# A change to a kernel

A Trainium2 kernel in Tile. Each change is traced through the code before it is run; then its result is given, and at the end why.

## The inputs

From the reference program:

~~~python
D_MODEL = 1024
BATCH = 1
SEQ = 2048
DEPTH = 1
CHUNK = 64
POOL_WIDTH = D_MODEL // 2
POOL_GROUPS = 4
POOL_GROUP_DIM = POOL_WIDTH // POOL_GROUPS
POOL_WINDOWS = (2, 4, 8, 16)
CONV_WIDTH = D_MODEL // 2
CONV_K = 31
D_FF = 4 * D_MODEL
IN_COLS = POOL_WIDTH + 2 * CONV_WIDTH + 2 * D_MODEL
EPS = 1e-6
kernel_name = "hybrid_pool_conformer_conv_gated_block"
_drawn_inputs = setup_inputs
def setup_inputs(seed: int = 0) -> dict:
    key = jax.random.key(seed)
    ks = jax.random.split(key, 20)
    L, D = DEPTH, D_MODEL
    nrm = lambda k, shape, fan_in: jax.random.normal(k, shape, jnp.float32) * (fan_in ** -0.5)
    gain = lambda k, shape: 1.0 + 0.05 * jax.random.normal(k, shape, jnp.float32)
    return {
        "x": jax.random.normal(ks[0], (BATCH, SEQ, D), jnp.float32),
        "norm_mix_pre": gain(ks[1], (L, D)),
        "w_in": nrm(ks[2], (L, D, IN_COLS), D),
        "pool_w": nrm(ks[3], (L, POOL_GROUPS, POOL_GROUP_DIM, POOL_GROUP_DIM), POOL_GROUP_DIM),
        "pool_scale": gain(ks[4], (L, POOL_WIDTH)),
        "w_pool_out": nrm(ks[5], (L, POOL_WIDTH, D), POOL_WIDTH),
        "conv_w": nrm(ks[6], (L, CONV_K, CONV_WIDTH), CONV_K),
        "conv_b": 0.02 * jax.random.normal(ks[7], (L, CONV_WIDTH), jnp.float32),
        "conv_ln_g": gain(ks[8], (L, CONV_WIDTH)),
        "conv_ln_b": 0.02 * jax.random.normal(ks[9], (L, CONV_WIDTH), jnp.float32),
        "w_conv_out": nrm(ks[10], (L, CONV_WIDTH, D), CONV_WIDTH),
        "w_o": nrm(ks[11], (L, D, D), D),
        "norm_mix_post": gain(ks[12], (L, D)),
        "norm_mlp_pre": gain(ks[13], (L, D)),
        "w_up": nrm(ks[14], (L, D, D_FF), D),
        "w_down": nrm(ks[15], (L, D_FF, D), D_FF),
        "norm_mlp_post": gain(ks[16], (L, D)),
    }
def setup_inputs(seed=0):
    import zlib
    import numpy as np
    out = dict(_drawn_inputs(seed))
    spreads = {}
    factors = {'conv_b': 3.583, 'conv_ln_b': 6.818}
    for name, (base, spread) in spreads.items():
        noise = np.random.default_rng([zlib.crc32(name.encode()), seed]).standard_normal(out[name].shape)
        drawn = base * np.exp(spread * noise) if base else spread * noise
        out[name] = __import__('jax').numpy.asarray(drawn.astype(out[name].dtype))
    for name, factor in factors.items():
        out[name] = (out[name] * factor).astype(out[name].dtype)
    return out
~~~

## The kernel

This version passes the check below.

~~~python
from contextlib import ExitStack
import concourse.bass as bass
import concourse.tile as tile
from concourse import mybir
from concourse._compat import with_exitstack
from concourse.masks import make_identity
F32 = mybir.dt.float32
F32R = mybir.dt.float32r
I32 = mybir.dt.int32
AF = mybir.ActivationFunctionType
ALU = mybir.AluOpType
NOSYNC = mybir.DependencyInfo(mybir.DependencyClass.NoSync, mybir.DependencyReason.SCHED_ONLY)
P = 128
D = 1024
SEQ = 2048
T = 512
NB = SEQ // T
DC = D // P
CW = 512
CC = CW // P
TAPS = 31
DFF = 4096
WINDOWS = (2, 4, 8, 16)
HALO = 16
EPS = 1e-6
AHEAD = 150
URGENT = 1000
MAGIC = float(0x5F3759DF)
C_PRE = 0
C_PSC = 8
C_CB = 12
C_LG = 16
C_LB = 20
C_POST = 24
C_MPRE = 32
C_MPOST = 40
C_CNT = 48
C_CW = C_CNT + 4 * HALO
NCONST = C_CW + CC * TAPS
def f32(ap):
    return ap.bitcast(F32)
@with_exitstack
def block_kernel(
    ctx: ExitStack,
    tc: tile.TileContext,
    xt: bass.AP,
    w_in: bass.AP,
    w_pool: bass.AP,
    w_po: bass.AP,
    w_co: bass.AP,
    w_o: bass.AP,
    w_up: bass.AP,
    w_down: bass.AP,
    params: bass.AP,
    out: bass.AP,
):
    nc = tc.nc
    def pool(name, bufs, **kw):
        return ctx.enter_context(tc.tile_pool(name=name, bufs=bufs, **kw))
    PS = dict(space=bass.MemoryType.PSUM)
    p_const = pool("const", 1)
    p_a = pool("pa", 16)
    p_b = pool("pb", 16)
    p_x = pool("px", 16)
    p_acc = pool("pacc", 8)
    p_yz = pool("pyz", 9)
    p_tr = pool("ptr", 5)
    p_sg = pool("psg", 3)
    p_u = pool("pu", 2)
    p_s = pool("psc", 2)
    p_ss = pool("pss", 2)
    p_r = pool("prr", 2)
    p_sm = pool("psm", 4)
    p_wr = pool("pwr", 2)
    p_wh = pool("pwh", 3)
    p_wl = pool("pwl", 3)
    ps_mm = pool("psmm", 5, **PS)
    ps_st = pool("psst", 1, **PS)
    ps_rb = pool("psrb", 2, **PS)
    seq = [0]
    def nm(s):
        seq[0] += 1
        return f"{s}_{seq[0]}"
    def mk(pl, tag, dt=F32, shape=(P, T)):
        return pl.tile(list(shape), dt, tag=tag, name=nm(tag))
    cst = p_const.tile([P, NCONST], F32, tag="cst", name="cst")
    nc.sync.dma_start(cst, params)
    ident = p_const.tile([P, P], F32, tag="ident", name="ident")
    make_identity(nc, ident)
    ones = p_const.tile([P, P], F32, tag="ones", name="ones")
    nc.gpsimd.memset(ones, 1.0)
    inv_d = p_const.tile([P, 1], F32, tag="invd", name="inv_d")
    nc.gpsimd.memset(inv_d, 1.0 / D)
    inv_c = p_const.tile([P, 1], F32, tag="invc", name="inv_c")
    nc.gpsimd.memset(inv_c, 1.0 / CW)
    mean_c = p_const.tile([P, P], F32, tag="meanc", name="mean_c")
    nc.gpsimd.memset(mean_c, 1.0 / CW)
    v = [p_const.tile([P, TAPS - 1 + T], F32, tag=f"v{c}", name=f"v{c}") for c in range(CC)]
    uh = [p_const.tile([P, HALO], F32, tag=f"uh{c}", name=f"uh{c}") for c in range(CC)]
    for c in range(CC):
        nc.gpsimd.memset(v[c][:, : TAPS - 1], 0.0)
        nc.gpsimd.memset(uh[c], 0.0)
    def col(i):
        return cst[:, i : i + 1]
    def load_w(src, n=D):
        with tc.high_priority(offset=AHEAD):
            raw = mk(p_wr, "wr", F32, (P, D))
            hi = mk(p_wh, "wh", F32R, (P, D))
            lo = mk(p_wl, "wl", F32R, (P, D))
            nc.sync.dma_start(raw[:, :n], src)
            nc.scalar.copy(hi[:, :n], raw[:, :n])
            nc.vector.tensor_tensor(lo[:, :n], raw[:, :n], f32(hi[:, :n]), op=ALU.subtract)
        return hi, lo
    def product(w, at, rhs, lab="mm", c0=0, c1=T):
        ps = ps_mm.tile([P, T], F32, tag="mm", name=nm(lab))
        n = len(rhs)
        order = [(0, k, p) for k in range(n - 1) for p in (0, 1)]
        order += [(1, k, 0) for k in range(n - 1)]
        order += [(0, n - 1, 0), (0, n - 1, 1), (1, n - 1, 0)]
        for i, (wp, k, xp) in enumerate(order):
            nc.tensor.matmul(
                ps[:, c0:c1],
                w[wp][:, (at + k) * P : (at + k + 1) * P],
                rhs[k][xp][:, c0:c1],
                start=(i == 0),
                stop=(i == len(order) - 1),
            )
        return ps[:, c0:c1]
    def split(src, pl, tag):
        hi = mk(pl, tag, F32R)
        lo = mk(pl, tag, F32R)
        nc.scalar.copy(hi, src)
        i = nc.vector.tensor_tensor(lo, src, f32(hi), op=ALU.subtract)
        return (hi, lo), i
    def add_square(ss, src, first):
        if first:
            nc.scalar.activation(ss, src, AF.Square)
        else:
            sq = mk(p_tr, "tr")
            nc.scalar.activation(sq, src, AF.Square)
            nc.vector.tensor_tensor(ss, ss, sq, op=ALU.add)
    def inv_rms(ss, inv_n):
        with tc.high_priority(offset=URGENT):
            return inv_rms_(ss, inv_n)
    def inv_rms_(ss, inv_n):
        G = T // P
        st = mk(ps_st, "st", F32, (P, G))
        for g in range(G):
            nc.tensor.matmul(
                st[:, g : g + 1], ss[:, g * P : (g + 1) * P], inv_n, start=True, stop=True
            )
        a = mk(p_sm, "sa", F32, (P, G))
        nc.vector.tensor_scalar(a, st, EPS, None, op0=ALU.add)
        h = mk(p_sm, "sh", I32, (P, G))
        nc.vector.tensor_scalar(h, a.bitcast(I32), 1, None, op0=ALU.logical_shift_right)
        y = mk(p_sm, "sy", I32, (P, G))
        nc.vector.tensor_scalar(y, h, -1.0, MAGIC, op0=ALU.mult, op1=ALU.add)
        y = f32(y)
        for _ in range(3):
            t = mk(p_sm, "s1", F32, (P, G))
            nc.vector.tensor_tensor(t, y, y, op=ALU.mult)
            t2 = mk(p_sm, "s2", F32, (P, G))
            nc.vector.scalar_tensor_tensor(t2, t, -0.5, a, op0=ALU.mult, op1=ALU.mult)
            y2 = mk(p_sm, "sy", F32, (P, G))
            nc.vector.scalar_tensor_tensor(y2, t2, 1.5, y, op0=ALU.add, op1=ALU.mult)
            y = y2
        dg = mk(p_tr, "tr")
        nc.vector.tensor_tensor(
            dg.rearrange("p (g q) -> p g q", g=G),
            ident.unsqueeze(1).to_broadcast([P, G, P]),
            y.unsqueeze(2).to_broadcast([P, G, P]),
            op=ALU.mult,
        )
        rb = mk(ps_rb, "rb")
        nc.tensor.matmul(rb, ones, dg, start=True, stop=True)
        return rb
    def load_x(b):
        x = []
        for c in range(DC):
            t = mk(p_x, "x")
            nc.sync.dma_start(t, xt[b, :, c * T : (c + 1) * T])
            x.append(t)
        return x
    def norm_in(x):
        ss = mk(p_ss, "ss")
        for c in range(DC):
            add_square(ss, x[c], c == 0)
        rb = inv_rms(ss, inv_d)
        r = mk(p_r, "r")
        nc.scalar.copy(r, rb)
        return r
    def normed(x, r, gain, pl, tag, after=None):
        h = []
        for c in range(DC):
            t = mk(p_tr, "tr")
            i = nc.vector.scalar_tensor_tensor(t, x[c], col(gain + c), r, op0=ALU.mult, op1=ALU.mult)
            if after is not None:
                tc.add_manual_dep(i.ins, after, NOSYNC, reason="slots")
            hc, _ = split(t, pl, tag)
            h.append(hc)
        return h
    def glu(h, first):
        for c in range(CC):
            if not first:
                nc.vector.tensor_copy(v[c][:, : TAPS - 1], v[c][:, T:])
            w = load_w(w_in[12 - CC + c])
            pg = product(w, 0, h, 'glug')
            sg = mk(p_sg, "sg")
            nc.scalar.activation(sg, pg, AF.Sigmoid)
            w = load_w(w_in[4 + c])
            pa = product(w, 0, h, 'glua')
            nc.vector.tensor_tensor(v[c][:, TAPS - 1 :], pa, sg, op=ALU.mult)
    def conv_steps(z):
        y = []
        for c in range(CC):
            acc = mk(p_yz, "yz")
            y.append(acc)
            for k in range(TAPS):
                wk = col(C_CW + c * TAPS + k)
                if k == 0:
                    nc.vector.tensor_scalar(
                        acc, v[c][:, :T], wk, col(C_CB + c), op0=ALU.mult, op1=ALU.add
                    )
                else:
                    nc.vector.scalar_tensor_tensor(
                        acc, v[c][:, k : k + T], wk, acc, op0=ALU.mult, op1=ALU.add
                    )
                yield
        sm = mk(p_ss, "ss")
        nc.vector.tensor_tensor(sm, y[0], y[1], op=ALU.add)
        for c in range(2, CC):
            nc.vector.tensor_tensor(sm, sm, y[c], op=ALU.add)
        mu = mk(ps_rb, "rb")
        nc.tensor.matmul(mu, mean_c, sm, start=True, stop=True)
        yield
        ss = mk(p_ss, "ss")
        for c in range(CC):
            nc.vector.tensor_tensor(y[c], y[c], mu, op=ALU.subtract)
            add_square(ss, y[c], c == 0)
            yield
        rb = inv_rms(ss, inv_c)
        yield
        for c in range(CC):
            nc.vector.tensor_tensor(y[c], y[c], rb, op=ALU.mult)
            sg = mk(p_tr, "tr")
            nc.scalar.activation(sg, y[c], AF.Sigmoid, scale=col(C_LG + c), bias=col(C_LB + c))
            ln = mk(p_tr, "tr")
            nc.scalar.activation(ln, y[c], AF.Identity, scale=col(C_LG + c), bias=col(C_LB + c))
            nc.vector.tensor_tensor(y[c], ln, sg, op=ALU.mult)
            zc, _ = split(y[c], p_yz, "yz")
            z.append(zc)
            yield
    def pooled(g, ps, first):
        w = WINDOWS[g]
        u = mk(p_u, "u", F32, (P, HALO + T))
        nc.vector.tensor_copy(u[:, :HALO], uh[g])
        nc.scalar.copy(u[:, HALO:], ps)
        nc.vector.tensor_copy(uh[g], u[:, T:])
        s, m = u, 1
        while m < w:
            lo = HALO - (w - 2 * m)
            s2 = mk(p_s, "s", F32, (P, HALO + T))
            nc.vector.tensor_tensor(
                s2[:, lo:], s[:, lo:], s[:, lo - m : HALO + T - m], op=ALU.add
            )
            s, m = s2, 2 * m
        if first:
            nc.vector.tensor_tensor(
                s[:, HALO : HALO + w],
                s[:, HALO : HALO + w],
                cst[:, C_CNT + g * HALO : C_CNT + g * HALO + w],
                op=ALU.mult,
            )
        t = mk(p_tr, "tr")
        nc.vector.scalar_tensor_tensor(
            t, s[:, HALO:], 1.0 / w, u[:, HALO:], op0=ALU.mult, op1=ALU.subtract
        )
        return t
    def mixer(b, h, z, pl, tag, bg):
        pw = load_w(w_pool, CW)
        pin = []
        for g in range(CC):
            ps = product(load_w(w_in[g]), 0, h, 'pool')
            t = pooled(g, ps, b == 0)
            pin.append(split(t, pl, tag)[0])
            bg(7)
        mixed = []
        ma = []
        def mix(g):
            ps = product(pw, g, [pin[g]], 'mix')
            hi, lo = mk(pl, tag, F32R), mk(pl, tag, F32R)
            nc.scalar.activation(hi, ps, AF.Copy, scale=col(C_PSC + g))
            nc.vector.scalar_tensor_tensor(
                lo, ps, col(C_PSC + g), f32(hi), op0=ALU.mult, op1=ALU.subtract
            )
            mixed.append((hi, lo))
        wpo = wco = None
        sgs = {}
        LAG = 2
        for m in range(DC + LAG):
            if m < DC:
                pg = product(load_w(w_in[12 + m]), 0, h, "ga")
                sg = mk(p_sg, "sg")
                nc.scalar.activation(sg, pg, AF.Sigmoid)
                sgs[m] = sg
            if m == LAG - 1:
                for g in range(CC):
                    mix(g)
            m -= LAG
            if m < 0:
                continue
            if m % 2 == 0:
                wpo = load_w(w_po[m // 2])
            pa = product(wpo, CC * (m % 2), mixed, "A")
            t = mk(p_acc, "acc")
            nc.vector.tensor_tensor(t, pa, sgs.pop(m), op=ALU.mult)
            ma.append(t)
            bg(14)
        bg(1000)
        merged = []
        last = None
        for m in range(DC):
            pg = product(load_w(w_in[20 + m]), 0, h, 'gb')
            sg = mk(p_tr, "tr")
            nc.scalar.activation(sg, pg, AF.Sigmoid)
            if m % 2 == 0:
                wco = load_w(w_co[m // 2])
            pb = product(wco, CC * (m % 2), z, 'B')
            nc.vector.tensor_tensor(sg, pb, sg, op=ALU.mult)
            nc.vector.tensor_tensor(sg, sg, ma[m], op=ALU.add)
            hl, last = split(sg, pl, tag)
            merged.append(hl)
        return merged, last.ins.name
    def out_proj(merged):
        o = []
        ss = mk(p_ss, "ss")
        for m in range(DC):
            ps = product(load_w(w_o[m]), 0, merged, 'wo')
            t = mk(p_acc, "acc")
            nc.scalar.copy(t, ps)
            add_square(ss, ps, m == 0)
            o.append(t)
        return o, ss
    def residual(x, o, ss, gain):
        rb = inv_rms(ss, inv_d)
        for m in range(DC):
            nc.vector.scalar_tensor_tensor(o[m], o[m], col(gain + m), rb, op0=ALU.mult, op1=ALU.mult)
            nc.vector.tensor_tensor(x[m], x[m], o[m], op=ALU.add)
            yield m
    def mlp(h2, pl, tag, bg, at_end):
        acc = []
        ss = None
        name = None
        for q in range(4):
            f = []
            for j in range(8):
                ps = product(load_w(w_up[8 * q + j]), 0, h2, 'up')
                t = mk(p_tr, "tr")
                nc.scalar.activation(t, ps, AF.Relu)
                nc.scalar.activation(t, t, AF.Square)
                hl, last = split(t, pl, tag)
                name = last.ins.name
                f.append(hl)
                bg(3)
            if q == 3:
                at_end(name)
                ss = mk(p_ss, "ss")
            for m in range(DC):
                ps = product(load_w(w_down[8 * q + m]), 0, f, 'down')
                if q == 0:
                    t = mk(p_acc, "acc")
                    acc.append(t)
                    nc.scalar.copy(t, ps)
                else:
                    nc.vector.tensor_tensor(acc[m], acc[m], ps, op=ALU.add)
                if q == 3:
                    add_square(ss, acc[m], m == 0)
                bg(3)
        return acc, ss
    A, B = (p_a, "a"), (p_b, "b")
    x = load_x(0)
    r = norm_in(x)
    h = normed(x, r, C_PRE, *A)
    glu(h, True)
    z = []
    conv = conv_steps(z)
    def bg(n):
        for _ in range(n):
            if next(conv, 0) == 0:
                break
    for b in range(NB):
        z_now = z
        merged, name = mixer(b, h, z_now, *B, bg)
        if b + 1 < NB:
            xn = load_x(b + 1)
            rn = norm_in(xn)
            hg = normed(xn, rn, C_PRE, *A, after=name)
        o, ss = out_proj(merged)
        if b + 1 < NB:
            glu(hg, False)
            z = []
            conv = conv_steps(z)
        ss2 = mk(p_ss, "ss")
        for m in residual(x, o, ss, C_POST):
            add_square(ss2, x[m], m == 0)
        h2 = normed(x, inv_rms(ss2, inv_d), C_MPRE, *B)
        nxt = []
        def at_end(name):
            if b + 1 < NB:
                nxt.extend(normed(xn, rn, C_PRE, *B, after=name))
        acc, ss = mlp(h2, *A, bg, at_end)
        bg(1000)
        for m in residual(x, acc, ss, C_MPOST):
            nc.sync.dma_start(out[b, :, m * T : (m + 1) * T], x[m])
        if b + 1 < NB:
            x, h = xn, nxt
        A, B = B, A
def kernel(**inputs):
    import numpy as np
    import concourse.bacc as bacc
    from concourse.bass_utils import run_bass_kernel_spmd
    g = {k: np.asarray(a)[0] for k, a in inputs.items()}
    def tiles(w):
        k, m = w.shape
        return w.reshape(k // P, P, m // P, P).transpose(2, 1, 0, 3)
    def pairs(w):
        return tiles(w).reshape(4, 2, P, 4, P).transpose(0, 2, 1, 3, 4)
    def cols(w):
        return w.reshape(-1, P).T
    counts = np.stack(
        [w / np.minimum(np.arange(1, HALO + 1, dtype=np.float32), w) for w in WINDOWS]
    ).astype(np.float32)
    params = np.concatenate(
        [
            cols(g["norm_mix_pre"]),
            cols(g["pool_scale"]),
            cols(g["conv_b"]),
            cols(g["conv_ln_g"]),
            cols(g["conv_ln_b"]),
            cols(g["norm_mix_post"]),
            cols(g["norm_mlp_pre"]),
            cols(g["norm_mlp_post"]),
            np.broadcast_to(counts.reshape(1, -1), (P, 4 * HALO)),
            g["conv_w"].reshape(TAPS, CC, P).transpose(2, 1, 0).reshape(P, CC * TAPS),
        ],
        axis=1,
    )
    arrays = {
        "xt": g["x"].reshape(NB, T, DC, P).transpose(0, 3, 2, 1).reshape(NB, P, DC * T),
        "w_in": tiles(g["w_in"]).reshape(28, P, D),
        "w_pool": g["pool_w"].transpose(1, 0, 2).reshape(P, CW),
        "w_po": pairs(g["w_pool_out"]).reshape(4, P, D),
        "w_co": pairs(g["w_conv_out"]).reshape(4, P, D),
        "w_o": tiles(g["w_o"]).reshape(8, P, D),
        "w_up": tiles(g["w_up"]).reshape(32, P, D),
        "w_down": np.stack([tiles(w) for w in g["w_down"].reshape(4, D, D)]).reshape(32, P, D),
        "params": params,
    }
    arrays = {k: np.ascontiguousarray(a) for k, a in arrays.items()}
    nc = bacc.Bacc("TRN2", target_bir_lowering=False, num_devices=1)
    args = [nc.dram_tensor(k, a.shape, F32, kind="ExternalInput").ap() for k, a in arrays.items()]
    args.append(nc.dram_tensor("out", (NB, P, DC * T), F32, kind="ExternalOutput").ap())
    with tile.TileContext(nc) as tc:
        block_kernel(tc, *args)
    r = run_bass_kernel_spmd(nc, [arrays], core_ids=[0])
    y = np.asarray(r.results[0]["out"]).reshape(NB, P, DC, T)
    return y.transpose(0, 3, 2, 1).reshape(1, SEQ, D)
~~~

## The check

Each version is built for the chip and then run in the instruction-level simulator with its race detector on. The run must end, and the outputs must be finite and agree with the reference within bounds. A version can fail by a data race, a semaphore race, a deadlock, NaN or inf, wrong values, a read of memory that it has not written, or a refusal by the build. The simulator fills memory that was never written with NaN and refuses most reads of bytes that still belong to an earlier tile. Tile gives a tile its slot at its first write; tiles of one tag take their slots in the order in which the code first writes them, while other ready work may be reordered; a deadlock over slots is found when the kernel is built. The race detector takes semaphore waits and drains, with what follows from them, as order. Queue order serves between TensorE's matmuls and transposes, except in the row-tile case below; on another engine it does not order a compute instruction's write after an earlier compute instruction's read, whatever the distance. It also counts as data races, when nothing orders them, two engines on one PSUM bank and 32-partition quadrant, reads included; two matmuls from different row tiles of one tiling mode into one bank and quadrant; and two Pool instructions in which different Q7 cores both read or both write the same 16 partitions, the cores being counted from each operand's start partition. A wait on an engine's compute instruction covers its earlier compute instructions. Most reads of SBUF or PSUM bytes last written under another tensor's name are refused, padding included.

## Change 1, to the kernel above

~~~diff
--- before.py
+++ after.py
@@ -87,14 +87,14 @@
     nc.sync.dma_start(cst, params)
     ident = p_const.tile([P, P], F32, tag="ident", name="ident")
     make_identity(nc, ident)
-    ones = p_const.tile([P, P], F32, tag="ones", name="ones")
-    nc.gpsimd.memset(ones, 1.0)
+    ones = p_const.tile([P, P], F32R, tag="ones", name="ones")
+    nc.gpsimd.memset(f32(ones), 1.0)
     inv_d = p_const.tile([P, 1], F32, tag="invd", name="inv_d")
     nc.gpsimd.memset(inv_d, 1.0 / D)
     inv_c = p_const.tile([P, 1], F32, tag="invc", name="inv_c")
     nc.gpsimd.memset(inv_c, 1.0 / CW)
-    mean_c = p_const.tile([P, P], F32, tag="meanc", name="mean_c")
-    nc.gpsimd.memset(mean_c, 1.0 / CW)
+    mean_c = p_const.tile([P, P], F32R, tag="meanc", name="mean_c")
+    nc.gpsimd.memset(f32(mean_c), 1.0 / CW)
     v = [p_const.tile([P, TAPS - 1 + T], F32, tag=f"v{c}", name=f"v{c}") for c in range(CC)]
     uh = [p_const.tile([P, HALO], F32, tag=f"uh{c}", name=f"uh{c}") for c in range(CC)]
     for c in range(CC):
@@ -132,47 +132,57 @@
         nc.scalar.copy(hi, src)
         i = nc.vector.tensor_tensor(lo, src, f32(hi), op=ALU.subtract)
         return (hi, lo), i
-    def add_square(ss, src, first):
+    def add_square(ss, src, first, c0=0, c1=T):
         if first:
-            nc.scalar.activation(ss, src, AF.Square)
+            nc.scalar.activation(ss[:, c0:c1], src, AF.Square)
         else:
-            sq = mk(p_tr, "tr")
+            sq = mk(p_tr, "tr")[:, c0:c1]
             nc.scalar.activation(sq, src, AF.Square)
-            nc.vector.tensor_tensor(ss, ss, sq, op=ALU.add)
-    def inv_rms(ss, inv_n):
+            nc.vector.tensor_tensor(ss[:, c0:c1], ss[:, c0:c1], sq, op=ALU.add)
+    def inv_rms(ss, inv_n, c0=0, c1=T):
         with tc.high_priority(offset=URGENT):
-            return inv_rms_(ss, inv_n)
-    def inv_rms_(ss, inv_n):
-        G = T // P
+            return inv_rms_(ss, inv_n, c0, c1)
+    def inv_rms_(ss, inv_n, c0, c1):
+        G = (c1 - c0) // P
         st = mk(ps_st, "st", F32, (P, G))
         for g in range(G):
             nc.tensor.matmul(
-                st[:, g : g + 1], ss[:, g * P : (g + 1) * P], inv_n, start=True, stop=True
-            )
-        a = mk(p_sm, "sa", F32, (P, G))
+                st[:, g : g + 1],
+                ss[:, c0 + g * P : c0 + (g + 1) * P],
+                inv_n,
+                start=True,
+                stop=True,
+            )
+        def sm(tag, dt=F32):
+            return mk(p_sm, tag, dt, (P, T // P))[:, :G]
+        a = sm("sa")
         nc.vector.tensor_scalar(a, st, EPS, None, op0=ALU.add)
-        h = mk(p_sm, "sh", I32, (P, G))
+        h = sm("sh", I32)
         nc.vector.tensor_scalar(h, a.bitcast(I32), 1, None, op0=ALU.logical_shift_right)
-        y = mk(p_sm, "sy", I32, (P, G))
+        y = sm("sy", I32)
         nc.vector.tensor_scalar(y, h, -1.0, MAGIC, op0=ALU.mult, op1=ALU.add)
         y = f32(y)
         for _ in range(3):
-            t = mk(p_sm, "s1", F32, (P, G))
+            t = sm("s1")
             nc.vector.tensor_tensor(t, y, y, op=ALU.mult)
-            t2 = mk(p_sm, "s2", F32, (P, G))
+            t2 = sm("s2")
             nc.vector.scalar_tensor_tensor(t2, t, -0.5, a, op0=ALU.mult, op1=ALU.mult)
-            y2 = mk(p_sm, "sy", F32, (P, G))
+            y2 = sm("sy")
             nc.vector.scalar_tensor_tensor(y2, t2, 1.5, y, op0=ALU.add, op1=ALU.mult)
             y = y2
-        dg = mk(p_tr, "tr")
-        nc.vector.tensor_tensor(
-            dg.rearrange("p (g q) -> p g q", g=G),
-            ident.unsqueeze(1).to_broadcast([P, G, P]),
-            y.unsqueeze(2).to_broadcast([P, G, P]),
-            op=ALU.mult,
-        )
-        rb = mk(ps_rb, "rb")
-        nc.tensor.matmul(rb, ones, dg, start=True, stop=True)
+        yh, yl = sm("sp", F32R), sm("sq", F32R)
+        nc.vector.tensor_copy(yh, y)
+        nc.vector.tensor_tensor(yl, y, f32(yh), op=ALU.subtract)
+        rb = mk(ps_rb, "rb")[:, c0:c1]
+        for i, part in enumerate((yh, yl)):
+            dg = mk(p_tr, "tr", F32R)[:, : c1 - c0]
+            nc.vector.tensor_tensor(
+                dg.rearrange("p (g q) -> p g q", g=G),
+                ident.unsqueeze(1).to_broadcast([P, G, P]),
+                f32(part).unsqueeze(2).to_broadcast([P, G, P]),
+                op=ALU.mult,
+            )
+            nc.tensor.matmul(rb, ones, dg, start=(i == 0), stop=(i == 1))
         return rb
     def load_x(b):
         x = []
@@ -189,26 +199,45 @@
         r = mk(p_r, "r")
         nc.scalar.copy(r, rb)
         return r
-    def normed(x, r, gain, pl, tag, after=None):
+    def normed(x, r, gain, pl, tag, after=None, h=None, c0=0, c1=T):
+        if h is None:
+            h = []
+        for c in range(DC):
+            if len(h) == c:
+                h.append((mk(pl, tag, F32R), mk(pl, tag, F32R)))
+            hi, lo = (a[:, c0:c1] for a in h[c])
+            t = mk(p_tr, "tr")[:, c0:c1]
+            i = nc.vector.scalar_tensor_tensor(
+                t, x[c][:, c0:c1], col(gain + c), r, op0=ALU.mult, op1=ALU.mult
+            )
+            if after is not None:
+                tc.add_manual_dep(i.ins, after, NOSYNC, reason="slots")
+            nc.scalar.copy(hi, t)
+            nc.vector.tensor_tensor(lo, t, f32(hi), op=ALU.subtract)
+        return h
+    def scaled(x, gain, pl, tag):
         h = []
         for c in range(DC):
-            t = mk(p_tr, "tr")
-            i = nc.vector.scalar_tensor_tensor(t, x[c], col(gain + c), r, op0=ALU.mult, op1=ALU.mult)
-            if after is not None:
-                tc.add_manual_dep(i.ins, after, NOSYNC, reason="slots")
-            hc, _ = split(t, pl, tag)
-            h.append(hc)
+            hi, lo = mk(pl, tag, F32R), mk(pl, tag, F32R)
+            nc.scalar.activation(hi, x[c], AF.Copy, scale=col(gain + c))
+            nc.vector.scalar_tensor_tensor(
+                lo, x[c], col(gain + c), f32(hi), op0=ALU.mult, op1=ALU.subtract
+            )
+            h.append((hi, lo))
         return h
-    def glu(h, first):
+    def glu(h, r=None):
         for c in range(CC):
-            if not first:
+            if r is None:
                 nc.vector.tensor_copy(v[c][:, : TAPS - 1], v[c][:, T:])
-            w = load_w(w_in[12 - CC + c])
-            pg = product(w, 0, h, 'glug')
+            pg = product(load_w(w_in[12 - CC + c]), 0, h, "glug")
             sg = mk(p_sg, "sg")
-            nc.scalar.activation(sg, pg, AF.Sigmoid)
-            w = load_w(w_in[4 + c])
-            pa = product(w, 0, h, 'glua')
+            if r is None:
+                nc.scalar.activation(sg, pg, AF.Sigmoid)
+            else:
+                nc.vector.tensor_tensor(sg, pg, r, op=ALU.mult)
+                nc.scalar.activation(sg, sg, AF.Sigmoid)
+                nc.vector.tensor_tensor(sg, sg, r, op=ALU.mult)
+            pa = product(load_w(w_in[4 + c]), 0, h, "glua")
             nc.vector.tensor_tensor(v[c][:, TAPS - 1 :], pa, sg, op=ALU.mult)
     def conv_steps(z):
         y = []
@@ -230,8 +259,11 @@
         nc.vector.tensor_tensor(sm, y[0], y[1], op=ALU.add)
         for c in range(2, CC):
             nc.vector.tensor_tensor(sm, sm, y[c], op=ALU.add)
-        mu = mk(ps_rb, "rb")
-        nc.tensor.matmul(mu, mean_c, sm, start=True, stop=True)
+        with tc.high_priority(offset=URGENT):
+            (sh, sl), _ = split(sm, p_tr, "tr")
+            mu = mk(ps_rb, "rb")
+            nc.tensor.matmul(mu, mean_c, sh, start=True, stop=False)
+            nc.tensor.matmul(mu, mean_c, sl, start=False, stop=True)
         yield
         ss = mk(p_ss, "ss")
         for c in range(CC):
@@ -316,72 +348,92 @@
             nc.vector.tensor_tensor(t, pa, sgs.pop(m), op=ALU.mult)
             ma.append(t)
             bg(14)
-        bg(1000)
         merged = []
         last = None
+        def gate_b(m, pl, tag):
+            pg = product(load_w(w_in[20 + m]), 0, h, "gb")
+            sg = mk(pl, tag)
+            nc.scalar.activation(sg, pg, AF.Sigmoid)
+            return sg
+        if b == 0:
+            sgs = {m: gate_b(m, p_x, "x") for m in range(DC)}
+        bg(1000)
         for m in range(DC):
-            pg = product(load_w(w_in[20 + m]), 0, h, 'gb')
-            sg = mk(p_tr, "tr")
-            nc.scalar.activation(sg, pg, AF.Sigmoid)
+            sg = sgs.pop(m) if b == 0 else gate_b(m, p_sg, "sg")
             if m % 2 == 0:
                 wco = load_w(w_co[m // 2])
-            pb = product(wco, CC * (m % 2), z, 'B')
+            pb = product(wco, CC * (m % 2), z, "B")
             nc.vector.tensor_tensor(sg, pb, sg, op=ALU.mult)
             nc.vector.tensor_tensor(sg, sg, ma[m], op=ALU.add)
             hl, last = split(sg, pl, tag)
             merged.append(hl)
         return merged, last.ins.name
-    def out_proj(merged):
-        o = []
-        ss = mk(p_ss, "ss")
+    def out_proj(merged, o, ss, c0=0, c1=T):
         for m in range(DC):
-            ps = product(load_w(w_o[m]), 0, merged, 'wo')
-            t = mk(p_acc, "acc")
-            nc.scalar.copy(t, ps)
-            add_square(ss, ps, m == 0)
-            o.append(t)
-        return o, ss
-    def residual(x, o, ss, gain):
-        rb = inv_rms(ss, inv_d)
+            ps = product(load_w(w_o[m]), 0, merged, "wo", c0, c1)
+            if len(o) == m:
+                o.append(mk(p_acc, "acc"))
+            nc.scalar.copy(o[m][:, c0:c1], ps)
+            add_square(ss, ps, m == 0, c0, c1)
+    def residual(x, o, ss, gain, c0=0, c1=T):
+        rb = inv_rms(ss, inv_d, c0, c1)
         for m in range(DC):
-            nc.vector.scalar_tensor_tensor(o[m], o[m], col(gain + m), rb, op0=ALU.mult, op1=ALU.mult)
-            nc.vector.tensor_tensor(x[m], x[m], o[m], op=ALU.add)
+            om, xm = o[m][:, c0:c1], x[m][:, c0:c1]
+            nc.vector.scalar_tensor_tensor(om, om, col(gain + m), rb, op0=ALU.mult, op1=ALU.mult)
+            nc.vector.tensor_tensor(xm, xm, om, op=ALU.add)
             yield m
-    def mlp(h2, pl, tag, bg, at_end):
+    def mlp_input(x, o, ss, h2, pl, tag, c0=0, c1=T):
+        ss2 = mk(p_ss, "ss")
+        for m in residual(x, o, ss, C_POST, c0, c1):
+            add_square(ss2, x[m][:, c0:c1], m == 0, c0, c1)
+        normed(x, inv_rms(ss2, inv_d, c0, c1), C_MPRE, pl, tag, h=h2, c0=c0, c1=c1)
+    HALVES = ((0, T // 2), (T // 2, T))
+    def mlp(h2, x, pl, tag, bg, at_end, last, ready, store):
         acc = []
-        ss = None
-        name = None
+        NJ = 3
         for q in range(4):
-            f = []
-            for j in range(8):
-                ps = product(load_w(w_up[8 * q + j]), 0, h2, 'up')
-                t = mk(p_tr, "tr")
+            f = [(mk(pl, tag, F32R), mk(pl, tag, F32R)) for _ in range(8)]
+            split_in = last and q == 0
+            jobs = [(j, 0, T) for j in range(8)]
+            ws = {}
+            if split_in:
+                jobs = [(j, *cs) for cs in HALVES for j in range(NJ)] + jobs[NJ:]
+            for j, c0, c1 in jobs:
+                if split_in and j == 0:
+                    ready(c0, c1)
+                if j not in ws:
+                    ws[j] = load_w(w_up[8 * q + j])
+                ps = product(ws[j], 0, h2, "up", c0, c1)
+                t = mk(p_tr, "tr")[:, c0:c1]
+                hi, lo = (a[:, c0:c1] for a in f[j])
                 nc.scalar.activation(t, ps, AF.Relu)
                 nc.scalar.activation(t, t, AF.Square)
-                hl, last = split(t, pl, tag)
-                name = last.ins.name
-                f.append(hl)
+                nc.scalar.copy(hi, t)
+                i = nc.vector.tensor_tensor(lo, t, f32(hi), op=ALU.subtract)
                 bg(3)
             if q == 3:
-                at_end(name)
+                at_end(i.ins.name)
                 ss = mk(p_ss, "ss")
-            for m in range(DC):
-                ps = product(load_w(w_down[8 * q + m]), 0, f, 'down')
-                if q == 0:
-                    t = mk(p_acc, "acc")
-                    acc.append(t)
-                    nc.scalar.copy(t, ps)
-                else:
-                    nc.vector.tensor_tensor(acc[m], acc[m], ps, op=ALU.add)
+            for c0, c1 in HALVES if last and q == 3 else ((0, T),):
+                for m in range(DC):
+                    ps = product(load_w(w_down[8 * q + m]), 0, f, "down", c0, c1)
+                    if q == 0:
+                        acc.append(mk(p_acc, "acc"))
+                        nc.scalar.copy(acc[m], ps)
+                    else:
+                        am = acc[m][:, c0:c1]
+                        nc.vector.tensor_tensor(am, am, ps, op=ALU.add)
+                        if q == 3:
+                            add_square(ss, am, m == 0, c0, c1)
+                    bg(3)
                 if q == 3:
-                    add_square(ss, acc[m], m == 0)
-                bg(3)
-        return acc, ss
+                    store(acc, ss, c0, c1)
     A, B = (p_a, "a"), (p_b, "b")
     x = load_x(0)
+    h = scaled(x, C_PRE, *B)
     r = norm_in(x)
+    glu(h, r)
     h = normed(x, r, C_PRE, *A)
-    glu(h, True)
     z = []
     conv = conv_steps(z)
     def bg(n):
@@ -389,30 +441,33 @@
             if next(conv, 0) == 0:
                 break
     for b in range(NB):
-        z_now = z
-        merged, name = mixer(b, h, z_now, *B, bg)
-        if b + 1 < NB:
+        last = b + 1 == NB
+        merged, name = mixer(b, h, z, *B, bg)
+        o, h2, nxt = [], [], []
+        ss = mk(p_ss, "ss")
+        if last:
+            def ready(c0, c1):
+                out_proj(merged, o, ss, c0, c1)
+                mlp_input(x, o, ss, h2, *A, c0, c1)
+        else:
             xn = load_x(b + 1)
             rn = norm_in(xn)
             hg = normed(xn, rn, C_PRE, *A, after=name)
-        o, ss = out_proj(merged)
-        if b + 1 < NB:
-            glu(hg, False)
+            out_proj(merged, o, ss)
+            glu(hg)
             z = []
             conv = conv_steps(z)
-        ss2 = mk(p_ss, "ss")
-        for m in residual(x, o, ss, C_POST):
-            add_square(ss2, x[m], m == 0)
-        h2 = normed(x, inv_rms(ss2, inv_d), C_MPRE, *B)
-        nxt = []
+            mlp_input(x, o, ss, h2, *B)
+            ready = None
         def at_end(name):
-            if b + 1 < NB:
+            if not last:
                 nxt.extend(normed(xn, rn, C_PRE, *B, after=name))
-        acc, ss = mlp(h2, *A, bg, at_end)
+        def store(acc, ss, c0, c1):
+            for m in residual(x, acc, ss, C_MPOST, c0, c1):
+                nc.sync.dma_start(out[b, :, m * T + c0 : m * T + c1], x[m][:, c0:c1])
+        mlp(h2, x, *(B if last else A), bg, at_end, last, ready, store)
         bg(1000)
-        for m in residual(x, acc, ss, C_MPOST):
-            nc.sync.dma_start(out[b, :, m * T : (m + 1) * T], x[m])
-        if b + 1 < NB:
+        if not last:
             x, h = xn, nxt
         A, B = B, A
 def kernel(**inputs):
~~~

### Trace

1. Hunks, in order.
 - `ones`, `mean_c`: become F32R tiles, memset through `f32(...)`.
 - `add_square`, `inv_rms`: take column ranges `c0:c1`. Small tiles are `(P, 4)` sliced to `:G`, with new tags `sp` and `sq`. `rb` is now two accumulating matmuls over `yh` and `yl`, with two `dg` tiles from `tr`.
 - `normed`: takes `h`, `c0`, `c1`. `scaled` is new, and `glu(h, r)` applies `r` after the product.
 - `conv_steps`: `sm` is split into two `tr` tiles, giving two matmuls into `mu`.
 - `mixer`: `gate_b`. At b = 0 eight gates sit in tag `x`, otherwise in tag `sg`.
 - `out_proj`, `residual`, `mlp_input`: column ranges.
 - `mlp`: `jobs`, the weight cache `ws`, `NJ = 3`, halves for the last block, `ready` and `store`.
 - Main loop: the last block exchanges A and B and defers `out_proj` into `ready`.

2. F32R constants. The memset writes the same bytes that the matmul reads, under the same tile name. 1.0 and 1/512 are powers of two, so nothing is lost by rounding. Whether the builder wants another kind of producer for a F32R operand is not shown by the printed lines.

3. `inv_rms_` at full width: G = 4, and `st` gets four one-column matmuls, each with `start=True`. Each clears bits of its bank only, not data, as the Trainium skill's PSUM page states, and none of the four accumulates. For a half, G = 2 and the columns are `c0 + g * P`. All of `a`, `h`, `y` are written over `:G` before being read. In `rb`, part 0 starts and part 1 adds, with no other start in that bank between them, since each `rb` tile owns its bank. The values sum to `yh + yl = y`.

4. `scaled` and the first `glu`. h is x·gain in the 16 `b` slots. Multiplying the product by `r` per column commutes with the contraction, because `r` is the same on every partition. For `sg`: `pg*r`, Sigmoid, `*r`, then `pa*sg` equals `(pa*r)*sigmoid(pg*r)`. The history columns of `v` are zeroed by the memset. The pin tiles of `mixer(0)` take `b` slots once `glu` has read h, and nothing earlier needs them.

5. Gates in tag `x` at b = 0. x takes 8 of 16 slots and the gates the other 8. `load_x(1)` comes after the mixer, when each gate is released by `split(sg, pl, tag)`. The gates need only h, so no cycle arises. `bg(7)` four times and `bg(14)` eight times give 140 steps, against 124 + 1 + 4 + 1 + 4 = 134 conv steps, so z is complete before it is read. For b > 0, `sg` has 3 slots and one gate is live per trip.

6. Conv mean. The two `tr` tiles from `split(sm, p_tr, "tr")` are read by the two matmuls and released. `mu` accumulates `sh` then `sl`. This closes.

7. Tag `ss`, 2 slots. In a middle block `ss = mk(p_ss, "ss")` is named before `norm_in`, but its first write is in `out_proj`. The norm tile is gone after its `inv_rms`. `ss` and `ss2` are then two. In the last block `ss` stays live across both halves and `ss2` comes twice in turn, so two are enough. Each `inv_rms` half reads only columns already written.

8. Last block, pools. The mixer leaves `merged` as 16 tiles in B. `mlp_input(..., *A, ...)` puts h2 in A, where h is finished. `mlp` then receives B for f. Jobs run as (0,0,256), (1,0,256), (2,0,256), (0,256,512), (1,256,512), (2,256,512), (3,0,512) and on. Question: can f[0] of the first half get a slot? `merged` holds all 16 until the second `out_proj`, so `nc.scalar.copy(hi, t)` for j = 0, 1, 2 has to wait. Meanwhile three `t` tiles keep three of the five `tr` slots. Two `tr` slots remain, and one is enough for each `sq` in `out_proj`. The three products drain from PSUM through the Relu into `t`. By itself this wait could resolve, provided that the second `out_proj` can run.

9. Can the second `out_proj` run? It needs weights. `p_wh = pool("pwh", 3)` and `p_wl = pool("pwl", 3)` are unchanged, and every `load_w` makes one `wh` and one `wl` tile. Walk the last block at q = 0:
 - `ready(0, 256)`: loads `w_o[0]` to `w_o[7]`, each released after its product. No blockage.
 - Job (0,0,256): `ws[0] = load_w(w_up[0])`, slot one.
 - Job (1,0,256): `ws[1]`, slot two.
 - Job (2,0,256): `ws[2]`, slot three. All three `wh` and all three `wl` slots are now held.
 - Job (0,256,512): `if split_in and j == 0: ready(c0, c1)` runs first. `out_proj` calls `load_w(w_o[0])` anew, needing a fourth `wh` and a fourth `wl`.

10. When is a slot of `ws` freed? A tile is released after all its accessors. `if j not in ws` is false in the second half, so `product(ws[0], 0, h2, "up", 256, 512)` reads the same tile again, and the same goes for `ws[1]` and `ws[2]`. Those products read `rhs[k][xp][:, 256:512]` of h2. These columns are written by `normed` in the second `mlp_input`, which needs `rb` from the second `ss2`, then `residual`, then `o[m][:, 256:512]`, which is the product with `w_o`. That product needs a `wh` slot.

11. Can reordering open the circle? The first write of the `w_o` copy needs a slot held by `ws[0..2]`. Their remaining readers need data computed from that copy. `w_o` could not take a slot ahead of `ws[2]` either, since first writes of one tag follow code order. `high_priority` changes the order of ready work and not the slot count. The circle is a true data dependency with no schedule around it: w_o slot → ws release → up product, second half → h2 second half → out_proj second half → w_o slot. With two cached weights a slot would have remained; the count is 3 against 3.

12. Remaining places. `store` per half reads `acc` columns that are complete after that half's loop, and x halves are updated before their own DMA. `HALVES if last and q == 3` reloads `w_down` per half, each released at once. In middle blocks `split_in` is False and each `ws[j]` is used once, so they run through.

13. Forecast: the scheduler should find no slot for the second-half `w_o[0]` copy in the last block, on every order, and the build should stop with a slot deadlock before anything is simulated. The only open doubt ahead of it is the builder's view of the F32R constants in step 2, which no line shows as a refusal.

Verdict before the run: it deadlocks (chance of passing: 4 in 100).

### Result

The version deadlocked.

~~~text
DeadlockException: Deadlock detected!
Tile wh_3111_16057 (needed by I-16060, InstTensorCopy from kernel.py::111) is waiting for a slot of tag 'wh' of pool 'pwh' (bufs=3); all of that tag's slots are held by wh_3096_15949, wh_3101_15985, wh_3106_16021.
Tile wr_3119_16124 (needed by I-16127, InstDMACopy from kernel.py::110) is waiting for a slot of tag 'wr' of pool 'pwr' (bufs=2); all of that tag's slots are held by wr_3110_16056, wr_3114_16089.
Tile a_2964_15483 (needed by I-15982, InstTensorCopy from kernel.py::411) is waiting for a slot of tag 'a' of pool 'pa' (bufs=16); all of that tag's slots are held by a_2896_15096, a_2897_15097, a_2904_15148, a_2905_15149, a_2915_15206, a_2916_15207, a_2923_15258, a_2924_15259, a_2934_15316, a_2935_15317, a_2942_15368, a_2943_15369, a_2953_15426, a_2954_15427, a_2961_15478, a_2962_15479.
If the tiles on a line above must be live at the same time, raise bufs= for their tag or give some of them another tag.
  line 518, in kernel: with tile.TileContext(nc) as tc:
~~~

## Trying a fix

Steps 9 to 11 hold: `wh_3096_15949`, `wh_3101_15985` and `wh_3106_16021` are the cached weights, `wh_3111_16057` the second half's `w_o[0]`. The `wr` and `a` lines follow from it. One `wh` and one `wl` slot must stay free; `NJ = 2` supplies both without 8 KiB more SBUF.

~~~diff
--- before.py
+++ after.py
@@ -391,5 +391,5 @@
     def mlp(h2, x, pl, tag, bg, at_end, last, ready, store):
         acc = []
-        NJ = 3
+        NJ = 2
         for q in range(4):
             f = [(mk(pl, tag, F32R), mk(pl, tag, F32R)) for _ in range(8)]
~~~

Two cached weights leave one `wh` and one `wl` slot, through which all eight second-half `w_o` tiles pass in turn; then `merged` frees its slots and f can be written. Two waiting `t` tiles leave three of five `tr` slots. Job 2 joins the full-width jobs, so every column is still covered, and no space is added. The remaining risk is a fault that the deadlock hid, such as the F32R constants or the half-width sums; this is the smaller weight. Chance of passing: 88 in 100.

The patched version passed the check.

The run confirms that two cached weights leave the build a schedule and that no second fault was hidden; the patched version was not run on a chip. The patch cures the fault. It gives up a part of the change: job 2 now runs at full width after the second `ready`, so less `up` work is independent of that half. Raising `bufs` of `pwh` and `pwl` was not tried.

## Why change 1 failed

The deciding rule comes from the check's text: tiles of one tag are first written in code order, so the second half's `w_o` tile cannot pass the cached ones. Tile in turn gives a held slot back only after all its tile's accessors, here the second-half products that read the cached weights. Before the change each `w_up` tile had one product as its reader, and `out_proj` had issued all its loads before `mlp` began. The one weight tile that waited for results of later `load_w` calls was `pw` in `mixer`, whose products read `pin[g]`; it holds one slot and leaves two for those loads.

On a chip. The build stops while the instructions are being ordered, so no program exists and nothing reaches a chip.

The trace in hindsight. The forecast was right, and steps 9 to 11 decided it. Step 8 also foresaw the third line, f's copy waiting on the 16 `merged` tiles, and judged rightly that this wait resolves once the second `out_proj` can run. The `wr` line was not named and is a consequence.

Step 11's remark that two cached weights would leave a slot is borne out by the patched version. The doubt in step 2 about the F32R constants is settled for the check, since the patched version keeps them and passed.

To carry over. When a change caches weight tiles for reuse in a later half, compare their number with the `bufs` of their tag, and look at every load of that tag issued between the two uses. If the second use depends on such a load, at least one slot must stay free; one is enough where those loads can be used and released in turn, as the eight `w_o` tiles are here.
